# A change to a kernel

A Trainium2 kernel in raw Bass. Each change is traced through the code before it is run; then its result is given, and at the end why.

## The inputs

From the reference program:

~~~python
D_MODEL = 2048
BATCH = 1
SEQ = 256
DEPTH = 2
MIX_WIDTH = D_MODEL
HEAD_DIM = 128
ATTN_WIDTH = MIX_WIDTH // 2
N_HEADS = ATTN_WIDTH // HEAD_DIM
POOL_WIDTH = MIX_WIDTH - ATTN_WIDTH
POOL_WINDOWS = (2, 4, 8, 16)
N_POOL_GROUPS = len(POOL_WINDOWS)
POOL_GROUP = POOL_WIDTH // N_POOL_GROUPS
IN_WIDTH = 3 * ATTN_WIDTH + POOL_WIDTH
DILATED_CONFIGS = ((128, 1), (512, 4), (2048, 16))
Q_BLOCK = 64
ROPE_DIM = HEAD_DIM // 4
ROPE_THETA = 500000.0
D_FF = 4 * D_MODEL
EPS = 1e-6
NEG_BIG = -1e30
kernel_name = "hybrid_dilated_attn_multiscale_pool_encoder"
_drawn_inputs = setup_inputs
def setup_inputs(seed: int = 0) -> dict:
    key = jax.random.key(seed)
    ks = jax.random.split(key, 16)
    f32 = jnp.float32
    def gain(k, n):
        return 1.0 + 0.05 * jax.random.normal(k, (DEPTH, n), f32)
    x = jax.random.normal(ks[0], (BATCH, SEQ, D_MODEL), f32)
    positions = jnp.broadcast_to(jnp.arange(SEQ, dtype=jnp.int32), (BATCH, SEQ))
    return {
        "x": x,
        "positions": positions,
        "g_mix_pre": gain(ks[1], D_MODEL),
        "w_in": jax.random.normal(ks[2], (DEPTH, D_MODEL, IN_WIDTH), f32) * D_MODEL ** -0.5,
        "g_attn_out": gain(ks[3], ATTN_WIDTH),
        "w_pool": jax.random.normal(ks[4], (DEPTH, N_POOL_GROUPS, POOL_GROUP, POOL_GROUP), f32) * POOL_GROUP ** -0.5,
        "pool_scale": 1.0 + 0.1 * jax.random.normal(ks[5], (DEPTH, POOL_WIDTH), f32),
        "g_pool_out": gain(ks[6], POOL_WIDTH),
        "w_out": jax.random.normal(ks[7], (DEPTH, MIX_WIDTH, D_MODEL), f32) * MIX_WIDTH ** -0.5,
        "g_mix_post": gain(ks[8], D_MODEL),
        "g_ffn_pre": gain(ks[9], D_MODEL),
        "w_up": jax.random.normal(ks[10], (DEPTH, D_MODEL, D_FF), f32) * D_MODEL ** -0.5,
        "w_down": jax.random.normal(ks[11], (DEPTH, D_FF, D_MODEL), f32) * D_FF ** -0.5,
        "g_ffn_post": gain(ks[12], D_MODEL),
    }
def setup_inputs(seed=0):
    import zlib
    import numpy as np
    out = dict(_drawn_inputs(seed))
    spreads = {}
    factors = {}
    for name, (base, spread) in spreads.items():
        noise = np.random.default_rng([zlib.crc32(name.encode()), seed]).standard_normal(out[name].shape)
        drawn = base * np.exp(spread * noise) if base else spread * noise
        out[name] = __import__('jax').numpy.asarray(drawn.astype(out[name].dtype))
    for name, factor in factors.items():
        out[name] = (out[name] * factor).astype(out[name].dtype)
    return out
~~~

## The kernel

This version passes the check below. Parts that the changes do not touch are left out, as marked.

~~~python
import numpy as np
import concourse.bass as bass
from concourse import mybir
F32 = mybir.dt.float32
F32R = mybir.dt.float32r
I32 = mybir.dt.int32
ALU = mybir.AluOpType
ACT = mybir.ActivationFunctionType
AX = mybir.AxisListType
P = 128
D = 2048
SEQ = 256
# ... lines 13 to 18 left out
D_FF = 4 * D
# ... lines 20 to 23 left out
CH = 512
KT = D // P
PAIRS = 4
FF_GROUPS = D_FF // D
UNITS_A = 8
CHUNKS = D // CH
HU_B1 = 2 * UNITS_A
HU_B2 = HU_B1 + CHUNKS
HU_F = HU_B2 + CHUNKS
HU_GROUP = 4 * CHUNKS
# ... lines 34 to 36 left out
ACC_F = ACC_B2 + CHUNKS
# ... lines 38 to 50 left out
COL_X1, COL_P, COL_A, COL_POST1, COL_X2, COL_POST2 = 0, 2, 4, 6, 8, 10
# ... lines 52 to 58 left out
POST_LAYER = 14
POST_SLOT = {(1, 0, 3): 0, (1, 1, 2): 1, (1, 1, 3): 0, (0, 0, 3): 0, (0, 1, 3): 1}
LAST_LAYER = 2
EDGE = max(WINDOWS) // 2
RING = 2 * PAIRS
RAW = PAIRS
XG_SLOTS = 2
T_INIT = POST_LAYER // 2
# ... lines 67 to 72 stand in the diff
    m, e = np.frexp(v)
    return float(np.ldexp(np.trunc(np.ldexp(m, bits)), int(e) - bits))
def build(nc, x_in, positions, g_mix_pre, w_in, g_attn_out, w_pool, pool_scale, g_pool_out,
          w_out, g_mix_post, g_ffn_pre, w_up, w_down, g_ffn_post, out):
    top = [((nc.sbuf_base + 31) // 32) * 32]
    def region(nbytes):
        at = top[0]
        top[0] += (nbytes + 31) // 32 * 32
        assert top[0] <= nc.sbuf_usable_end, top[0]
        return at
    def at(name, shape, dtype, offset):
        return nc.alloc_sbuf_tensor_at(name, shape, dtype, offset=offset)
    def own(name, shape, dtype=F32):
        return at(name, shape, dtype, region(4 * int(np.prod(shape[1:]))))
    x = own("x", [P, T, D])
    raw = own("raw", [P, RAW, 2 * CH])
    w_hi = own("w_hi", [P, RING, 2 * CH], F32R)
    w_lo = own("w_lo", [P, RING, 2 * CH], F32R)
# ... lines 91 to 100 left out
    f_hi = at("f_hi", [P, KT, SEQ], F32R, r_f)
    f_lo = at("f_lo", [P, KT, SEQ], F32R, r_f + 4 * KT * SEQ)
# ... lines 103 to 110 left out
    y_sum = at("y_sum", [P, 2 * SEQ], F32, r_f + 4 * KT * SEQ + 16 * SEQ)
    r_acc = region(4 * T * D)
    acc = at("acc", [P, T, D], F32, r_acc)
    pooled_all = at("pooled_all", [P, 2 * len(WINDOWS), SEQ], F32, r_acc)
    pooled_hi = at("pooled_hi", [P, 2 * len(WINDOWS), SEQ], F32R, r_acc)
    tmp_i = at("tmp_i", [P, T, SEQ], I32, r_acc + 4 * D)
    tmp = [at(f"tmp{n}", [P, T, SEQ], F32, r_acc + 4 * D + 2048 * (n + 1)) for n in range(3)]
    r_qkv = region(4 * 6 * T * CH)
    assert r_qkv == r_acc + 4 * T * D
    proj = at("proj", [P, UNITS_A, T, CH], F32, r_acc + 4 * D)
    r_pooled = r_acc + 4 * D + 4 * 6 * T * CH
    pooled = at("pooled", [P, 2 * len(WINDOWS), SEQ], F32, r_pooled)
    pooled_lo = at("pooled_lo", [P, 2 * len(WINDOWS), SEQ], F32R, r_pooled)
    junk = at("junk", [P, CH], F32, r_qkv + 4 * T * CH)
    h_f = at("h_f", [P, T, 4, P], F32, r_qkv + 8 * T * CH)
    act_f = at("act_f", [P, T, CH], F32, r_qkv)
    r_post = region(4 * D)
    post_row = at("post_row", [P, D], F32, r_post)
    w_pool_s = at("w_pool_s", [P, len(WINDOWS) * 2, GROUP], F32, r_post)
# ... lines 130 to 135 stand in the diff
    rows_mix = at("rows_mix", [2 * KT, P], F32, r_f)
    rows_others = at("rows_others", [5 * KT, P], F32, r_f + 4 * P)
    gains_d = own("gains_d", [P, 2, DEPTH + 1, KT])
    gains_half = own("gains_half", [P, 3, DEPTH + 1, KT // 2])
    gain = own("gain", [P, G_LAYER])
    cos_t = own("cos_t", [P, T, ROPE // 2])
    sin_t = own("sin_t", [P, T, ROPE // 2])
# ... lines 143 to 146 left out
    rstd = own("rstd", [P, 12])
# ... lines 148 to 158 left out
    acc_pair = [nc.alloc_psum_tensor(f"acc_pair{t}", [P, 2, CH], F32) for t in range(T)]
    acc_bank = [pair[:, 0, :] for pair in acc_pair]
    s_bank = [pair[:, 1, :] for pair in acc_pair]
    t_bank = [nc.alloc_psum_tensor(f"t_bank{n}", [P, CH], F32) for n in range(2)]
    o_bank = nc.alloc_psum_tensor("o_bank", [P, CH], F32)
    ssa_bank = nc.alloc_psum_tensor("ssa_bank", [P, CH], F32)
    sem = nc.alloc_semaphore
    gains_loaded, others_loaded, pos_loaded = (sem("gains_loaded"), sem("others_loaded"),
                                               sem("pos_loaded"))
    ones_made, warm_done = sem("ones_made"), sem("warm_done")
    x_loaded = [sem(f"x_loaded{n}") for n in range(2 * CHUNKS)]
    raw_loaded = [sem(f"raw_loaded{p}") for p in range(RAW)]
    raw_used, h_f_ready = sem("raw_used"), sem("h_f_ready")
    pool_w_loaded = sem("pool_w_loaded")
    post_row_loaded = sem("post_row_loaded")
    stored = sem("stored")
    hi_made, lo_made, w_used = sem("hi_made"), sem("lo_made"), sem("w_used")
    acc_done = sem("acc_done")
    acc_free = [sem(f"acc_free{t}") for t in range(T)]
    tb_done = [sem(f"tb_done{n}") for n in range(2)]
    tb_free = [sem(f"tb_free{n}") for n in range(2)]
    x_ready, xg_ready = sem("x_ready"), sem("xg_ready")
    st_hi, st_lo = sem("st_hi"), sem("st_lo")
    h_hi_made, h_lo_made = sem("h_hi_made"), sem("h_lo_made")
    sq_done, mean_ready, rstd_ready = sem("sq_done"), sem("mean_ready"), sem("rstd_ready")
# ... lines 184 to 189 stand in the diff
    ident_made, table_step, count_ready, bias_ready = (sem("ident_made"), sem("table_step"),
                                                      sem("count_ready"), sem("bias_ready"))
    angle_ready, rope_table_ready = sem("angle_ready"), sem("rope_table_ready")
    row_done, row_ready = sem("row_done"), sem("row_ready")
    pooled_made, pooled_hi_made = sem("pooled_made"), sem("pooled_hi_made")
    wp_hi_made = sem("wp_hi_made")
    u_step, pooled_ready, y_done = sem("u_step"), sem("pooled_ready"), sem("y_done")
    y_squared, y_hi_made, y_lo_made = sem("y_squared"), sem("y_hi_made"), sem("y_lo_made")
    y_summed, ssy_done = sem("y_summed"), sem("ssy_done")
    rope_step = sem("rope_step")
    qk_hi_made = sem("qk_hi_made")
    s_done, score_ready, max_ready = sem("s_done"), sem("score_ready"), sem("max_ready")
    exp_done, rden_ready, prob_ready = sem("exp_done"), sem("rden_ready"), sem("prob_ready")
    o_done, o_squared, o_summed = sem("o_done"), sem("o_squared"), sem("o_summed")
    ssa_done = sem("ssa_done")
    def h_cols(t):
        return slice(t * P, (t + 1) * P)
    def c_cols(c):
        return slice(c * CH, (c + 1) * CH)
    def halves(row):
        return row.rearrange("p (a n) -> p a n", a=2)
    def in_turn(row):
        return row.rearrange("p (a n) -> p n a", a=2)
    def put_back(row):
        return row.rearrange("p (n a) -> p a n", a=2)
    ld = bass.ds
# ... lines 216 to 221 left out
    def result_stands(eng, t, result, hu):
        if t == 0:
            eng.wait_ge(acc_done, result + 1)
        else:
            eng.wait_ge(w_used, RING + PAIRS * hu + PAIRS)
    with nc.Block() as block:
        @block.sync
        def _(sp):
            x_rows = x_in[0].rearrange("(t p) d -> t p d", p=P)
            def load_x(t, c):
                sp.dma_start(x[:, t, c_cols(c)], x_rows[t][:, c_cols(c)]
                             ).then_inc(x_loaded[t * CHUNKS + c], 16)
            def load_half(w, l, row, col, hu, which=range(PAIRS)):
                for p in which:
                    sp.wait_ge(lo_made, hu * PAIRS + p + 1)
                    src = w[ld(l, 1), ld(row + p * 2 * P, 2 * P), ld(col, CH)]
                    sp.dma_start(raw[:, p, :].rearrange("p (k c) -> p k c", k=2),
                                 src.rearrange("a (k p) c -> p (a k) c", p=P)
                                 ).then_inc(raw_loaded[p], 16)
            def load_unit(w, l, row, col, hu):
                load_half(w, l, row, col, hu)
                load_half(w, l, row + HALF_W, col, hu + 1)
            def load_post_row(g, l):
                src = g[ld(l, 1), :].to_broadcast([P, D])
                sp.dma_start(post_row[:, :], src).then_inc(post_row_loaded, 16)
            def load_wide(l, g, j, hu):
# ... lines 248 to 254 stand in the diff
                hu = l * HU_LAYER + HU_F + g * HU_GROUP
                with sp.Fori(0, CHUNKS) as u:
                    load_unit(w_up, l, 0, g * D + u * CH, hu + u * 2)
                load_wide(l, g, 0, hu + 2 * CHUNKS)
                if not last:
                    load_wide(l, g, 1, hu + 2 * CHUNKS + PAIR_HALVES)
                    return
                with sp.Fori(2, CHUNKS) as c:
                    load_unit(w_down, l, g * D, c * CH, hu + 2 * CHUNKS + c * 2)
# ... lines 264 to 274 left out
            sp.wait_ge(raw_used, 1)
# ... lines 276 to 285 left out
            for l in range(DEPTH):
# ... lines 287 to 290 left out
                sp.wait_ge(acc_done, l * ACC_LAYER + 1)
                sp.wait_ge(post_ready, T_INIT + l * POST_LAYER)
                if l > 0:
                    sp.wait_ge(last_ready, l * LAST_LAYER)
                sp.dma_start(w_pool_s[:, :, :],
                             w_pool[ld(l, 1)].rearrange("a g (c p) d -> p (a g c) d", p=P)
                             ).then_inc(pool_w_loaded, 16)
                load_unit(w_in, l, 0, 3 * HALF_W + CH, hu + 4)
                with sp.Fori(1, 6) as u:
                    load_unit(w_in, l, 0, u * CH, hu + 4 + u * 2)
                sp.wait_ge(pooled_ready, l * 8 + 8)
                load_post_row(g_mix_post, l)
                with sp.Fori(0, CHUNKS) as c:
                    load_half(w_out, l, HALF_W, c * CH, hu + HU_B1 + c)
                with sp.Fori(0, CHUNKS) as c:
# ... lines 306 to 314 stand in the diff
                for c in range(CHUNKS):
                    sp.wait_ge(x_ready, 16 * DEPTH + t * CHUNKS + c + 1)
                    sp.dma_start(out_rows[t][:, c_cols(c)], x[:, t, c_cols(c)]).then_inc(stored, 16)
            sp.wait_ge(stored, 16 * T * CHUNKS)
        @block.tensor
        def _(pe):
            def pair(t, p, hu, half, hi, lo, k0, bank, first, last, result):
                slot = half * PAIRS + p
                begin, end = first and p == 0, last and p == PAIRS - 1
                if begin:
                    pe.wait_ge(acc_free[t], result + 1)
                if t == 0:
                    pe.wait_ge(lo_made, hu * PAIRS + p + 1 + RAW)
                for k in range(2):
                    kt = k0 + 2 * p + k
                    xh, xl = hi[:, kt, h_cols(t)], lo[:, kt, h_cols(t)]
                    wh = in_turn(w_hi[:, slot, c_cols(k)])
                    wl = in_turn(w_lo[:, slot, c_cols(k)])
                    pe.matmul(bank[:, :], xh, wh, start=begin and k == 0, stop=False)
                    pe.matmul(bank[:, :], xh, wl, start=False, stop=False)
                    mm = pe.matmul(bank[:, :], xl, wh, start=False, stop=end and k == 1)
                if t == 1:
                    mm.then_inc(w_used, 1)
                elif end:
                    mm.then_inc(acc_done, 1)
# ... lines 340 to 347 left out
            def turned_unit(hu, result, before=None):
                for n in range(4):
                    b, half = n % 2, n // 2
                    if half == 0:
                        pe.wait_ge(acc_free[b], result + 1)
                    for p in range(PAIRS):
                        slot = half * PAIRS + p
                        if before is not None:
                            before(n, p)
                        if b == 0:
                            pe.wait_ge(lo_made, (hu + half) * PAIRS + p + 1 + RAW)
# ... lines 359 to 364 left out
                        for m, k, col in places:
                            x_hi = h_both[:, 2 * slot + k, 0, :]
                            mm = pe.matmul(acc_pair[b][:, m, 0:SEQ], w_lo[:, slot, col:col + P],
                                           x_hi.rearrange("p (a n) -> p n a", a=2),
                                           start=False, stop=(slot, k) == (7, 1))
                        if b == 1:
                            mm.then_inc(w_used, 1)
                    if (b, half) == (0, 1):
                        mm.then_inc(acc_done, 1)
# ... lines 374 to 417 left out
            def first_slot(t, k):
                mm = pe.matmul(acc_bank[t][:, :], h_f[:, t, k, :], in_turn(raw[:, 0, c_cols(k)]),
# ... lines 420 to 451 left out
            for l in range(DEPTH):
# ... lines 453 to 457 left out
                def spread_rstd(n, p):
                    if (n, p) == (0, 2):
                        pe.wait_ge(rstd_ready, T + l * RS_LAYER + RS_X1 + T)
                        for t in range(T):
                            mm = pe.matmul(o_bank[:, h_cols(t)],
# ... lines 463 to 469 left out
                def pool_out(g):
# ... lines 471 to 473 left out
                    for m in range(2):
                        for ct in range(2):
                            out_m = s_bank[g % 2][:, m * SEQ:(m + 1) * SEQ]
                            wh, wl = (part[:, 2 * g + ct, m * P:(m + 1) * P] for part in (wp_hi, wp_lo))
# ... lines 478 to 480 left out
                            mm = pe.matmul(out_m, wh, pl, start=False, stop=ct == 1)
                    mm.then_inc(y_done, 1)
                def sum_y():
                    pe.wait_ge(y_summed, l * 4 + 4)
                    for t in range(T):
                        for m in range(2):
                            mm = pe.matmul(ssa_bank[:, T + t:T + t + 1],
# ... lines 488 to 503 left out
                def scores(c):
                    for e in range(2):
# ... lines 506 to 510 left out
                        for t in range(T):
# ... lines 512 to 516 left out
                            mm = pe.matmul(out_t, ql, kh, start=False, stop=True)
# ... lines 518 to 529 left out
                def mix_values(c):
                    if c == 0:
                        for t in range(T):
                            pe.wait_ge(acc_free[t], a0 + 8 + 1)
# ... lines 534 to 536 left out
                    for e in range(2):
                        h = 2 * c + e
                        pe.wait_ge(tb_free[e], l * 8 + 2 * c + 2)
                        for kt in range(T):
                            mm = pe.matmul(o_bank[:, e * SEQ:(e + 1) * SEQ],
                                           proj[:, 6 + h // 4, kt, h_cols(h % 4)],
                                           probs_t[:, e, kt, :], start=kt == 0, stop=kt == 1)
                    mm.then_inc(o_done, 1)
# ... lines 545 to 574 left out
                for c0 in range(0, CHUNKS, 2):
                    for t in range(T):
                        for c in (c0, c0 + 1):
                            for p in range(PAIRS):
# ... lines 579 to 585 left out
                                if (c, t, p) == (0, 0, 0):
                                    pe.wait_ge(o_summed, l * 4 + 4)
                                    for tt in range(T):
                                        for e in range(2):
                                            o = e * SEQ + tt * P
                                            mm = pe.matmul(ssa_bank[:, tt:tt + 1],
                                                           o_sqsum[:, o:o + P], ones[:, :],
                                                           start=e == 0, stop=e == 1)
                                    mm.then_inc(ssa_done, 1)
                                if (c, t, p) == (2, 1, 3):
                                    h_turns(l, 1, (0, 1))
                                if (c, t) == (3, 1) and p in (1, 2):
                                    h_turns(l, 1, (p + 1,))
                def turn_f(t):
                    pe.wait_ge(f_ready, l * 32 + t + 1)
                    for j in range(4):
# ... lines 602 to 626 stand in the diff
                                    mm.then_inc(acc_done, 1)
                                elif i == SLOTS - 1:
                                    mm.then_inc(third_done, 1)
                def group(g, first, last):
                    hu = hu0 + HU_F + g * HU_GROUP
                    r = a0 + ACC_F + g * (2 * CHUNKS)
                    if first:
# ... lines 634 to 637 left out
                                turn_f(0)
                        unit(hu, r, h_hi, h_lo, up_first, True)
                        def up_second(n, p):
                            if (n, p) == (1, 2):
                                turn_f(1)
                        turned_unit(hu + 2, r + 1, up_second)
                    with pe.Fori(2 if first else 0, CHUNKS) as u:
# ... lines 645 to 650 stand in the diff
                        unit(hu + HU_GROUP - 4, r + 2 * CHUNKS - 2, f_hi, f_lo)
                        unit(hu + HU_GROUP - 2, r + 2 * CHUNKS - 1, f_hi, f_lo, down_last, True)
                    else:
                        down_wide(g, 1, hu + 2 * CHUNKS + PAIR_HALVES, r + CHUNKS + 2)
                group(0, True, False)
                with pe.Fori(1, FF_GROUPS - 1) as g:
                    group(g, False, False)
                group(FF_GROUPS - 1, False, True)
        @block.scalar
        def _(act):
            def split_hi(hu, half, which=range(PAIRS)):
                for p in which:
                    act.wait_ge(raw_loaded[p], hu * 16 + 16)
                    act.wait_ge(w_used, hu * PAIRS + p + 1)
                    act.copy(w_hi[:, half * PAIRS + p, :], raw[:, p, :]).then_inc(hi_made, 1)
            def h_hi_pair(bank, g, dst):
# ... lines 667 to 671 left out
            def stationary_hi(i, dst, slot, k):
                act.wait_ge(xg_ready, i + 1)
                act.copy(dst, xg[:, slot, :].rearrange("p (k n) -> p k n", k=k)).then_inc(st_hi, 1)
# ... lines 675 to 691 left out
            def activate(l, t):
                result_stands(act, t, l * ACC_LAYER + ACC_F, l * HU_LAYER + HU_F + 1)
                act.activation(halves(act_f[:, t, :]), put_back(acc_bank[t]), ACT.Relu
                               ).then_inc(acc_free[t], 1)
                act.wait_ge(acc_free[t], 1 + l * ACC_LAYER + ACC_F + 1)
# ... lines 697 to 708 left out
            def take_proj(l, u, t):
                act.wait_ge(rstd_ready, T + l * RS_LAYER + RS_X1 + t + 1)
                result_stands(act, t, l * ACC_LAYER + u, l * HU_LAYER + u * 2 + 1)
                act.mul(halves(proj_out(u, t)), put_back(acc_bank[t]), rstd[:, COL_X1 + t:COL_X1 + t + 1]
                        ).then_inc(acc_free[t], 1)
# ... lines 714 to 751 left out
            for l in range(DEPTH):
# ... lines 753 to 840 left out
                def take_mix(t, c):
                    act.wait_ge(rstd_ready, T + l * RS_LAYER + RS_P + 1)
                    result_stands(act, t, a0 + ACC_B1 + c, hu0 + HU_B1 + c)
                    act.mul(halves(acc[:, t, c_cols(c)]), put_back(acc_bank[t]),
                            rstd[:, COL_P + t:COL_P + t + 1]).then_inc(acc_free[t], 1)
                for c in range(CHUNKS):
# ... lines 847 to 851 left out
                    act.activation(o_sq[:, :], o_bank[:, :], ACT.Square).then_inc(o_squared, 1)
# ... lines 853 to 864 left out
                def post_square(base, n, result, t, c):
                    act.wait_ge(acc_free[t], 1 + result + 1)
                    act.wait_ge(sq_done, l * SQ_LAYER + base + n)
                    act.activation(junk[:, :], acc[:, t, ld(c * CH, CH)], ACT.Square,
                                   accum_out=ss_post[:, t, ld(c, 1)]).then_inc(sq_done, 1)
# ... lines 870 to 877 left out
                hu_f = hu0 + HU_F
# ... lines 879 to 887 left out
                split_hi(hu_f + 1, 1, (0,))
                def f_chunk_hi(t):
                    act.wait_ge(tb_done[t], l * TB_LAYER + TB_F + 1)
                    act.copy(f_out(f_hi, 0, t), t_bank[t][:, :].rearrange("p (k n) -> p k n", k=4)
                             ).then_inc(fhi_made, 1)
                def turned_hi(g, u, b):
                    act.wait_ge(f_ready, l * 32 + g * 8 + u * 2 + b + 1)
# ... lines 895 to 905 stand in the diff
                        h_first_unit(l, 1, hu)
                        split_hi(hu + 2, 0)
                        f_chunk_hi(0)
                        split_hi(hu + 3, 1, (0, 1, 2))
                        activate(l, 1)
                        split_hi(hu + 3, 1, (3,))
                        f_chunk_hi(1)
                        for u in range(1, CHUNKS):
                            if u > 1:
# ... lines 915 to 926 stand in the diff
                            post_square(SQ_F, ff_order(t, c), r + c, t, c)
                    c = 2
                    split_hi(hu + 8 + c * 2 + 2, 0)
                    post_square(SQ_F, c * 2, r + c, 0, c)
                    split_hi(hu + 8 + c * 2 + 3, 1)
                    post_square(SQ_F, c * 2 + 1, r + c, 1, c)
                    c = CHUNKS - 1
                    post_square(SQ_F, 2 * c, r + c, 0, c)
                    if l < DEPTH - 1:
                        split_hi(hu + HU_GROUP, 0, (0, 1, 2))
                        act.wait_ge(gain_ready, 4 + 2 * l + 2)
                        h_chunks(l + 1, 0, (0, 1))
                        split_hi(hu + HU_GROUP, 0, (3,))
                        h_chunks(l + 1, 0, (2,))
                    post_square(SQ_F, 2 * c + 1, r + c, 1, c)
                    if l < DEPTH - 1:
                        split_hi(hu + HU_GROUP + 1, 1, (0,))
# ... lines 944 to 950 left out
        def _(dve):
            def split_lo(hu, half, which=range(PAIRS)):
                for p in which:
                    dve.wait_ge(hi_made, hu * PAIRS + p + 1)
                    slot = half * PAIRS + p
                    dve.tensor_tensor(w_lo[:, slot, :], raw[:, p, :],
                                      w_hi[:, slot, :].bitcast(F32), ALU.subtract
                                      ).then_inc(lo_made, 1)
# ... lines 959 to 968 left out
            def add_posts(l, h, which):
                for i in which:
# ... lines 971 to 973 left out
                    part = acc[:, t, c_cols(c)]
                    if (h, t, c) in POST_SLOT:
                        part = xg[:, POST_SLOT[h, t, c], :]
                    if (t, c) == (0, CHUNKS - 1):
                        dve.wait_ge(last_ready, l * LAST_LAYER + h)
                    elif (l, i) == (DEPTH, 2 * CHUNKS - 1):
                        dve.wait_ge(last_ready, l * LAST_LAYER + 1)
                    else:
                        dve.wait_ge(post_ready, l * POST_LAYER + h * T_INIT
                                    + post_order(h, t, c) + 1)
                    dve.scalar_tensor_tensor(x[:, t, c_cols(c)], part,
                                             rstd[:, col:col + 1], x[:, t, c_cols(c)],
                                             ALU.mult, ALU.add).then_inc(x_ready, 1)
            def last_gain(l, h, t, result):
                c = CHUNKS - 1
                dve.wait_ge(post_row_loaded, l * 32 + 16 * (2 - h))
                dve.wait_ge(acc_free[t], 1 + result + 1)
                dve.tensor_tensor(xg[:, POST_SLOT[h, t, c], :], acc[:, t, c_cols(c)],
                                  post_row[:, c_cols(c)], ALU.mult).then_inc(last_ready, 1)
            def h_chunks(l, h, which):
                for i in which:
                    t, c = i // CHUNKS, i % CHUNKS
                    g = (G_MIX, G_FFN)[h] + 4 * c
                    for n in range(2):
                        dve.wait_ge(h_hi_made, h_pair(l, h, i) + 2)
                        for j in (2 * n, 2 * n + 1):
                            lo = dve.scalar_tensor_tensor(
# ... lines 1001 to 1005 left out
            def squares(l, which):
                for c in which:
# ... lines 1008 to 1013 left out
                    part = x[:, 1, c_cols(c)]
# ... lines 1015 to 1059 left out
            def h_chunk(t, c):
                for n in range(2):
                    dve.wait_ge(h_hi_made, 2 * (2 * c + t) + 2)
                    for j in (2 * n, 2 * n + 1):
                        g = G_MIX + 4 * c + j
                        lo = dve.scalar_tensor_tensor(
# ... lines 1066 to 1120 left out
            for l in range(DEPTH):
# ... lines 1122 to 1151 left out
                def pool_rows(g):
# ... lines 1153 to 1166 left out
                    part = pooled_all[:, 2 * g:2 * g + 2, :]
# ... lines 1168 to 1223 left out
                def y_rest(g):
                    dve.wait_ge(y_hi_made, l * 4 + g + 1)
                    for m in range(2):
                        col = G_POOL + 2 * g + m
                        lo = dve.scalar_tensor_tensor(
# ... lines 1229 to 1301 left out
                def mixed(t, c):
                    result_stands(dve, t, a0 + ACC_B2 + c, hu0 + HU_B2 + c)
                    dst = halves(acc[:, t, c_cols(c)])
# ... lines 1305 to 1312 left out
                dve.tensor_scalar(mean_sq[:, COL_A:COL_A + 2], ssa_bank[:, 0:2],
                                  1.0 / HALF_W, EPS, ALU.mult, ALU.add).then_inc(mean_ready, 1)
# ... lines 1315 to 1336 left out
                def f_chunk_lo(t):
                    dve.wait_ge(fhi_made, l * 32 + t + 1)
                    dve.tensor_tensor(f_out(f_lo, 0, t),
                                      t_bank[t][:, :].rearrange("p (k n) -> p k n", k=4),
                                      f_out(f_hi, 0, t).bitcast(F32), ALU.subtract
                                      ).then_inc(flo_made, 1)
                def turned_square(g, u, b):
# ... lines 1344 to 1346 left out
                    dve.tensor_reduce(act_f[:, b, :].rearrange("p (k a n) -> p k a n", k=2, a=2),
                                      acc_pair[b][:, :, :].rearrange("p k (s n a) -> p k a n s",
                                                                     s=2, a=2),
                                      AX.X, ALU.add).then_inc(acc_free[b], 1)
                    dve.wait_ge(acc_free[b], 1 + a0 + ACC_F + g * 8 + u + 1)
                    dve.scalar_tensor_tensor(z, z, 0.0, z, ALU.max, ALU.mult
                                             ).then_inc(f_ready, 1)
                def turned_lo(g, u, b):
                    dve.wait_ge(fhi_made, l * 32 + g * 8 + u * 2 + b + 1)
                    dve.tensor_tensor(f_part(f_lo, u, b),
                                      act_f[:, b, :].rearrange("p (k n) -> p k n", k=2),
                                      f_part(f_hi, u, b).bitcast(F32), ALU.subtract
                                      ).then_inc(flo_made, 1)
                def down_sum(g, c, t, first, bank):
                    dst = halves(acc[:, t, ld(c * CH, CH)])
                    over_mean = rstd[:, COL_X2 + t:COL_X2 + t + 1]
                    if first:
                        dve.tensor_scalar(dst, put_back(bank), over_mean, None, ALU.mult
                                          ).then_inc(acc_free[t], 1)
                    else:
                        dve.scalar_tensor_tensor(dst, put_back(bank), over_mean, dst,
                                                 ALU.mult, ALU.add).then_inc(acc_free[t], 1)
                def narrow_sum(g, c, t):
                    result_stands(dve, t, a0 + ACC_F + g * 8 + CHUNKS + c,
                                  hu0 + HU_F + g * HU_GROUP + 2 * CHUNKS + c * 2 + 1)
                    down_sum(g, c, t, False, acc_bank[t])
                def wide_sums(g, j, first):
                    result = a0 + ACC_F + g * 8 + CHUNKS + 2 * j
                    hu = hu0 + HU_F + g * HU_GROUP + 2 * CHUNKS + PAIR_HALVES * j
                    for t in range(T):
                        for c in range(2):
                            if t == 0:
                                dve.wait_ge(acc_done, result + c + 1)
                            elif c == 0:
                                dve.wait_ge(third_done, wide_done(l, g, j))
# ... lines 1382 to 1407 stand in the diff
                        f_chunk_lo(0)
                        split_lo(hu + 3, 1)
                        f_chunk_lo(1)
# ... lines 1411 to 1421 stand in the diff
                    c = 2
                    split_lo(hu + 8 + c * 2 + 2, 0)
                    narrow_sum(g, c, 0)
                    split_lo(hu + 8 + c * 2 + 3, 1, (0, 1))
                    narrow_sum(g, c, 1)
                    split_lo(hu + 8 + c * 2 + 3, 1, (2, 3))
                    c = CHUNKS - 1
                    for src, at_col in ((gains_d, G_MIX), (gains_half, G_ATTN)):
                        n = src.shape[1] * src.shape[3]
                        dve.tensor_copy(gain[:, at_col:at_col + n],
                                        src[:, :, ld(l + 1, 1), :].rearrange("p y a k -> p (y a) k")
# ... lines 1433 to 1455 left out
        def _(pool):
            def stationary_lo(i, hi, lo, slot, k):
                pool.wait_ge(st_hi, i + 1)
                pool.tensor_tensor(lo, xg[:, slot, :].rearrange("p (k n) -> p k n", k=k),
                                   hi.bitcast(F32), ALU.subtract).then_inc(st_lo, 1)
# ... lines 1461 to 1468 left out
            def post_gain(l, h, t, c):
                pool.wait_ge(sq_done, l * SQ_LAYER + (SQ_F, SQ_B2)[h]
                             + (ff_order, mix_order)[h](t, c) + 1)
                part = acc[:, t, c_cols(c)]
                pool.tensor_tensor(part, part, post_row[:, c_cols(c)], ALU.mult
                                   ).then_inc(post_ready, 1)
            def side_gain(h, t, c, result):
                pool.wait_ge(acc_free[t], 1 + result + 1)
                pool.tensor_tensor(xg[:, POST_SLOT[h, t, c], :], acc[:, t, c_cols(c)],
                                   post_row[:, c_cols(c)], ALU.mult).then_inc(post_ready, 1)
            pool.sem_inc(st_lo, XG_SLOTS)
            pool.sem_inc(rstd_ready, T)
            pool.sem_inc(post_ready, T_INIT)
# ... lines 1482 to 1493 left out
            def rope_tables():
# ... lines 1495 to 1507 left out
                for unit in (2.0 ** 20, 2.0 ** 9):
# ... lines 1509 to 1513 left out
                    part = whole - round(whole)
# ... lines 1515 to 1621 left out
~~~

## The check

Each version is built for the chip and then run in the instruction-level simulator with its race detector on. The run must end, and the outputs must be finite and agree with the reference within bounds. A version can fail by a data race, a semaphore race, a deadlock, NaN or inf, wrong values, a read of memory that it has not written, or a refusal by the build. The simulator fills memory that was never written with NaN and refuses most reads of bytes that still belong to an earlier tile. The race detector takes semaphore waits and drains, with what follows from them, as order. Queue order serves between TensorE's matmuls and transposes, except in the row-tile case below; on another engine it does not order a compute instruction's write after an earlier compute instruction's read, whatever the distance. It also counts as data races, when nothing orders them, two engines on one PSUM bank and 32-partition quadrant, reads included; two matmuls from different row tiles of one tiling mode into one bank and quadrant; and two Pool instructions in which different Q7 cores both read or both write the same 16 partitions, the cores being counted from each operand's start partition. A wait on an engine's compute instruction covers its earlier compute instructions. Most reads of SBUF or PSUM bytes last written under another tensor's name are refused, padding included.

## Change 1, to the kernel above

~~~diff
--- before.py
+++ after.py
@@ -67,6 +67,10 @@
 SLOTS = 2 * RING
 PAIR_HALVES = SLOTS // PAIRS
 WIDE_LAYER = 2 * FF_GROUPS - 1
+SEVEN_AT = (0, RING)
+K_ORDER = ((4, 5, 0, 1, 2, 3, 8, 9, 6, 7, 10, 11, 12, 13, 14, 15), tuple(range(2 * RING)))
+def seven_no(l, g, n):
+    return (l * FF_GROUPS + g) * len(SEVEN_AT) + n
 def wide_done(l, g, j):
     return l * WIDE_LAYER + g * 2 + j + 1
 def trunc_bits(v, bits):
@@ -130,6 +134,14 @@
     r_xg = region(4 * XG_SLOTS * CH)
     xg = at("xg", [P, XG_SLOTS, CH], F32, r_xg)
     rope_tmp = at("rope_tmp", [P, 4, 4, 4, ROPE // 2], F32, r_xg)
+    q_sum = at("q_sum", [P, 4, CH], F32, r_post)
+    t_hi = at("t_hi", [P, 3, CH], F32R, r_qkv + 12 * CH)
+    t_sum = at("t_sum", [P, 3, CH], F32, r_qkv + 24 * CH)
+    t_lo = at("t_lo", [P, 3, CH], F32R, r_qkv + 24 * CH)
+    s_hi = [at("s_hi0", [P, 4, P], F32R, r_qkv + 36 * CH), at("s_hi1", [P, 4, P], F32R, r_qkv + 44 * CH)]
+    r_s = (r_qkv + 40 * CH, r_xg)
+    s_sum = [at(f"s_sum{n}", [P, 4, P], F32, r_s[n]) for n in range(2)]
+    s_lo = [at(f"s_lo{n}", [P, 4, P], F32R, r_s[n]) for n in range(2)]
     ident = own("ident", [P, P])
     bias = own("bias", [P, T, SEQ])
     over_count = own("over_count", [P, len(WINDOWS), SEQ])
@@ -184,6 +196,10 @@
     x_squared = sem("x_squared")
     post_ready, last_ready = sem("post_ready"), sem("last_ready")
     third_done = sem("third_done")
+    s_step, s_hi_made, s_lo_made = sem("s_step"), sem("s_hi_made"), sem("s_lo_made")
+    t_step, t_third = sem("t_step"), sem("t_third")
+    t_hi_made, t_lo_made, t_used = sem("t_hi_made"), sem("t_lo_made"), sem("t_used")
+    p_free, q_step = sem("p_free"), sem("q_step")
     f_ready, fhi_made, flo_made = sem("f_ready"), sem("fhi_made"), sem("flo_made")
     setup_done, gains_turned, gains_ready, gain_ready = (sem("setup_done"), sem("gains_turned"),
                                                          sem("gains_ready"), sem("gain_ready"))
@@ -248,7 +264,7 @@
                 for i in range(SLOTS):
                     p = i % PAIRS
                     sp.wait_ge(lo_made, (hu + i // PAIRS) * PAIRS + p + 1)
-                    src = w_down[ld(l, 1), ld(g * D + i * P, P), ld(j * 2 * CH, 2 * CH)]
+                    src = w_down[ld(l, 1), ld(g * D + K_ORDER[j][i] * P, P), ld(j * 2 * CH, 2 * CH)]
                     sp.dma_start(raw[:, p, :], src.rearrange("a p c -> p (a c)")
                                  ).then_inc(raw_loaded[p], 16)
             def load_group(l, g, last=False):
@@ -306,9 +322,6 @@
                     load_half(w_out, l, 0, c * CH, hu + HU_B2 + c)
                 with sp.Fori(0, FF_GROUPS - 1) as g:
                     load_group(l, g)
-                sp.wait_ge(post_ready, T_INIT + l * POST_LAYER + POST_LAYER // 2)
-                sp.wait_ge(last_ready, l * LAST_LAYER + 1)
-                load_post_row(g_ffn_post, l)
                 load_group(l, FF_GROUPS - 1, True)
             out_rows = out[0].rearrange("(t p) d -> t p d", p=P)
             for t in range(T):
@@ -602,25 +615,60 @@
                         tr = pe.transpose(t_bank[t][:, h_cols(j)], act_f[:, t, h_cols(j)],
                                           ident[:, :])
                     tr.then_inc(tb_done[t], 1)
+                def three(bank, xh, xl, wh, wl, start, stop):
+                    pe.matmul(bank, xh, in_turn(wh), start=start, stop=False)
+                    pe.matmul(bank, xh, in_turn(wl), start=False, stop=False)
+                    return pe.matmul(bank, xl, in_turn(wh), start=False, stop=stop)
+                def seven(g, n, hu, result):
+                    i = SEVEN_AT[n]
+                    no, s0, s1 = seven_no(l, g, n), i % RING, i % RING + 1
+                    k0, k1 = K_ORDER[0][i], K_ORDER[0][i + 1]
+                    first, last = n == 0, n == len(SEVEN_AT) - 1
+                    left, right = c_cols(0), c_cols(1)
+                    early, late = h_cols(0), h_cols(1)
+                    sh, sl = s_hi[n], s_lo[n]
+                    pe.wait_ge(flo_made, l * 32 + g * 8 + k1 // 2 + 1)
+                    pe.wait_ge(s_lo_made, no + 1)
+                    pe.wait_ge(lo_made, (hu + i // PAIRS) * PAIRS + 2 + RAW)
+                    pe.wait_ge(t_lo_made, no + 1)
+                    if first and not (isinstance(g, int) and l + g == 0):
+                        pe.wait_ge(p_free, 4 * (l * FF_GROUPS + g))
+                    three(t_bank[1][:, :], sh[:, 0, :], sl[:, 0, :], t_hi[:, 0, :], t_lo[:, 0, :],
+                          first, last)
+                    three(o_bank[:, :], sh[:, 1, :], sl[:, 1, :], t_hi[:, 1, :], t_lo[:, 1, :],
+                          first, last)
+                    three(ssa_bank[:, :], sh[:, 2, :], sl[:, 2, :], w_hi[:, s0, right],
+                          w_lo[:, s0, right], first, last)
+                    three(t_bank[0][:, :], f_hi[:, k0, early], f_lo[:, k0, early], w_hi[:, s0, left],
+                          w_lo[:, s0, left], first, last).then_inc(w_used, 1)
+                    if first:
+                        pe.wait_ge(acc_free[0], result + 1)
+                    three(acc_pair[0][:, 0, :], f_hi[:, k1, early], f_lo[:, k1, early],
+                          w_hi[:, s1, left], w_lo[:, s1, left], first, False)
+                    three(acc_pair[0][:, 1, :], sh[:, 3, :], sl[:, 3, :], w_hi[:, s1, right],
+                          w_lo[:, s1, right], first, False).then_inc(w_used, 1)
+                    if first:
+                        pe.wait_ge(acc_free[1], result + 1)
+                    three(acc_pair[1][:, 0, :], f_hi[:, k1, late], f_lo[:, k1, late],
+                          t_hi[:, 2, :], t_lo[:, 2, :], first, False).then_inc(t_used, 1)
                 def down_wide(g, j, hu, result):
                     for i in range(SLOTS):
-                        slot = i % RING
+                        slot, kt = i % RING, K_ORDER[j][i]
+                        if j == 0 and i in SEVEN_AT:
+                            seven(g, SEVEN_AT.index(i), hu, result)
+                        if j == 0 and i - i % 2 in SEVEN_AT:
+                            continue
                         pe.wait_ge(lo_made, (hu + i // PAIRS) * PAIRS + i % PAIRS + 1 + RAW)
                         if j == 0:
-                            pe.wait_ge(flo_made, l * 32 + g * 8 + i // 2 + 1)
+                            pe.wait_ge(flo_made, l * 32 + g * 8 + kt // 2 + 1)
                         for t in range(T):
-                            xh, xl = f_hi[:, i, h_cols(t)], f_lo[:, i, h_cols(t)]
                             for c in range(2):
-                                if i == 0 and j == 0 and c == 0:
-                                    pe.wait_ge(acc_free[t], result + 1)
-                                if i == 0 and j == 1:
+                                if i == 0:
                                     pe.wait_ge(acc_free[t], result + c)
-                                bank = acc_pair[t][:, c, :]
-                                wh = in_turn(w_hi[:, slot, c_cols(c)])
-                                wl = in_turn(w_lo[:, slot, c_cols(c)])
-                                pe.matmul(bank, xh, wh, start=i == 0, stop=False)
-                                pe.matmul(bank, xh, wl, start=False, stop=False)
-                                mm = pe.matmul(bank, xl, wh, start=False, stop=i == SLOTS - 1)
+                                begin = i == 0 if j else i == 2 and (t, c) == (1, 1)
+                                mm = three(acc_pair[t][:, c, :], f_hi[:, kt, h_cols(t)],
+                                           f_lo[:, kt, h_cols(t)], w_hi[:, slot, c_cols(c)],
+                                           w_lo[:, slot, c_cols(c)], begin, i == SLOTS - 1)
                                 if (t, c) == (1, 1):
                                     mm.then_inc(w_used, 1)
                                 elif i == SLOTS - 1 and t == 0:
@@ -645,6 +693,7 @@
                         turned_unit(hu + u * 2, r + u)
                     def down_last(n, p):
                         if (n, p) in ((2, 3), (3, 2), (3, 3)) and l < DEPTH - 1:
+                            pe.wait_ge(p_free, 4 * FF_GROUPS * (l + 1))
                             h_turns(l + 1, 0, (0, 1) if n == 2 else (p,))
                     down_wide(g, 0, hu + 2 * CHUNKS, r + CHUNKS)
                     if last:
@@ -895,11 +944,27 @@
                     act.copy(f_part(f_hi, u, b),
                              act_f[:, b, :].rearrange("p (k n) -> p k n", k=2)
                              ).then_inc(fhi_made, 1)
+                def s_rest(g, n):
+                    act.wait_ge(s_step, 4 * seven_no(l, g, n) + 4)
+                    act.copy(s_hi[n][:, :, :], s_sum[n][:, :, :]).then_inc(s_hi_made, 1)
+                def seven_hi(g, n, hu):
+                    act.wait_ge(t_third, seven_no(l, g, n) + 1)
+                    split_hi(hu, 0, (0, 1))
+                    act.wait_ge(t_step, 3 * seven_no(l, g, n) + 3)
+                    act.copy(t_hi[:, :, :], t_sum[:, :, :]).then_inc(t_hi_made, 1)
+                    split_hi(hu, 0, (2, 3))
                 def turned_unit(g, u, hu):
-                    split_hi(hu + 2, 0)
+                    if u == CHUNKS - 1:
+                        seven_hi(g, 0, hu + 2)
+                    else:
+                        split_hi(hu + 2, 0)
                     turned_hi(g, u, 0)
+                    if u == 1:
+                        s_rest(g, 0)
                     split_hi(hu + 3, 1)
                     turned_hi(g, u, 1)
+                    if u == 1:
+                        s_rest(g, 1)
                 def group(g, first, last):
                     hu = hu0 + HU_F + g * HU_GROUP
                     if first:
@@ -915,12 +980,16 @@
                                 h_squares(l, 1, u - 2)
                             turned_unit(g, u, hu + u * 2)
                     else:
-                        with act.Fori(0, CHUNKS) as u:
+                        for u in range(CHUNKS):
                             turned_unit(g, u, hu + u * 2)
-                    for n in range(PAIR_HALVES if last else 2 * PAIR_HALVES):
+                    seven_hi(g, 1, hu + 10)
+                    for n in range(1, PAIR_HALVES if last else 2 * PAIR_HALVES):
                         split_hi(hu + 8 + n + 2, n % 2)
                     if not last:
                         return
+                    act.wait_ge(q_step, 8 * (l + 1))
+                    act.dma_start(post_row[:, :], g_ffn_post[ld(l, 1), :].to_broadcast([P, D])
+                                  ).then_inc(post_row_loaded, 16)
                     r = a0 + ACC_F + g * 8 + CHUNKS
                     for c in range(2):
                         for t in range(T):
@@ -1382,26 +1451,115 @@
                             else:
                                 dve.wait_ge(w_used, RING + PAIRS * (hu + PAIR_HALVES))
                             down_sum(g, 2 * j + c, t, first, acc_pair[t][:, c, :])
-                def wide_pair(g, j, first):
+                def s_sums(g, n):
+                    no = 4 * seven_no(l, g, n)
+                    z = act_f[:, n, :].rearrange("p (k n) -> p k n", k=2)
+                    out = s_sum[n]
+                    dve.tensor_tensor(out[:, 0, :], z[:, 0, h_cols(1)], z[:, 1, h_cols(1)], ALU.add
+                                      ).then_inc(s_step, 1)
+                    dve.tensor_tensor(out[:, 2, :], z[:, 0, h_cols(0)], z[:, 0, h_cols(1)],
+                                      ALU.subtract).then_inc(s_step, 1)
+                    dve.wait_ge(s_step, no + 2)
+                    dve.tensor_tensor(out[:, 1, :], out[:, 0, :], z[:, 0, h_cols(0)], ALU.subtract
+                                      ).then_inc(s_step, 1)
+                    dve.wait_ge(s_step, no + 3)
+                    dve.tensor_tensor(out[:, 3, :], z[:, 1, h_cols(0)], out[:, 1, :], ALU.subtract
+                                      ).then_inc(s_step, 1)
+                def s_rest(g, n):
+                    dve.wait_ge(s_hi_made, seven_no(l, g, n) + 1)
+                    dve.tensor_tensor(s_lo[n][:, :, :], s_sum[n][:, :, :],
+                                      s_hi[n][:, :, :].bitcast(F32), ALU.subtract
+                                      ).then_inc(s_lo_made, 1)
+                def seven_lo(g, n, hu):
+                    no = seven_no(l, g, n)
+                    top_l, top_r = raw[:, 0, c_cols(0)], raw[:, 0, c_cols(1)]
+                    low_l, low_r = raw[:, 1, c_cols(0)], raw[:, 1, c_cols(1)]
+                    if not (isinstance(g, int) and l + g + n == 0):
+                        dve.wait_ge(t_used, no)
+                    dve.wait_ge(raw_loaded[0], hu * 16 + 16)
+                    dve.tensor_tensor(t_sum[:, 0, :], top_r, top_l, ALU.subtract
+                                      ).then_inc(t_step, 1)
+                    dve.wait_ge(raw_loaded[1], hu * 16 + 16)
+                    dve.tensor_tensor(top_r, low_r, top_r, ALU.subtract).then_inc(t_third, 1)
+                    dve.wait_ge(t_step, 3 * no + 1)
+                    dve.tensor_tensor(t_sum[:, 1, :], low_r, t_sum[:, 0, :], ALU.subtract
+                                      ).then_inc(t_step, 1)
+                    dve.wait_ge(t_step, 3 * no + 2)
+                    dve.tensor_tensor(t_sum[:, 2, :], low_l, t_sum[:, 1, :], ALU.subtract
+                                      ).then_inc(t_step, 1)
+                    split_lo(hu, 0, (0, 1))
+                    dve.wait_ge(t_hi_made, no + 1)
+                    dve.tensor_tensor(t_lo[:, :, :], t_sum[:, :, :], t_hi[:, :, :].bitcast(F32),
+                                      ALU.subtract).then_inc(t_lo_made, 1)
+                    split_lo(hu, 0, (2, 3))
+                def p_sums(g, first):
+                    dve.wait_ge(w_used, RING + PAIRS * (hu0 + HU_F + g * HU_GROUP + 10) + 1)
+                    for k, bank in enumerate((t_bank[0], t_bank[1], o_bank, ssa_bank)):
+                        dst = halves(q_sum[:, k, :])
+                        if first:
+                            dve.tensor_copy(dst, put_back(bank[:, :])).then_inc(p_free, 1)
+                        else:
+                            dve.tensor_tensor(dst, put_back(bank[:, :]), dst, ALU.add
+                                              ).then_inc(p_free, 1)
+                def combine():
+                    q1, q5, q6, q7 = (q_sum[:, k, :] for k in range(4))
+                    dve.wait_ge(p_free, 4 * FF_GROUPS * (l + 1))
+                    def into(t, c, part):
+                        dst = acc[:, t, c_cols(c)]
+                        dve.scalar_tensor_tensor(dst, part, rstd[:, COL_X2 + t:COL_X2 + t + 1], dst,
+                                                 ALU.mult, ALU.add).then_inc(q_step, 1)
+                    dve.tensor_tensor(q6, q6, q1, ALU.add).then_inc(q_step, 1)
+                    into(0, 0, q1)
+                    dve.wait_ge(q_step, 8 * l + 1)
+                    dve.tensor_tensor(q7, q7, q6, ALU.add).then_inc(q_step, 1)
+                    dve.tensor_tensor(q6, q6, q5, ALU.add).then_inc(q_step, 1)
+                    dve.wait_ge(q_step, 8 * l + 3)
+                    into(1, 0, q7)
+                    dve.tensor_tensor(q5, q5, q7, ALU.add).then_inc(q_step, 1)
+                    into(0, 1, q6)
+                    dve.wait_ge(q_step, 8 * l + 6)
+                    into(1, 1, q5)
+                    dve.wait_ge(q_step, 8 * l + 8)
+                def wide_pair(g, j, first, last=False):
                     hu = hu0 + HU_F + g * HU_GROUP + 2 * CHUNKS + PAIR_HALVES * j
-                    for n in range(PAIR_HALVES - 1):
-                        split_lo(hu + n + 2, n % 2)
+                    if j == 0:
+                        seven_lo(g, 1, hu + 2)
+                        split_lo(hu + 3, 1)
+                        split_lo(hu + 4, 0, (0, 1))
+                        p_sums(g, first)
+                        split_lo(hu + 4, 0, (2, 3))
+                        if last:
+                            combine()
+                    else:
+                        for n in range(PAIR_HALVES - 1):
+                            split_lo(hu + n + 2, n % 2)
                     split_lo(hu + PAIR_HALVES + 1, 1, (0, 1))
                     wide_sums(g, j, first)
                     split_lo(hu + PAIR_HALVES + 1, 1, (2, 3))
                 def group(g, first, last):
                     hu = hu0 + HU_F + g * HU_GROUP
                     def turned_unit(u):
-                        split_lo(hu + u * 2 + 2, 0)
+                        if u == CHUNKS - 1:
+                            seven_lo(g, 0, hu + u * 2 + 2)
+                        else:
+                            split_lo(hu + u * 2 + 2, 0)
+                        if u == 2:
+                            s_rest(g, 1)
                         if first and u > 1:
                             mean_x(l, 1, u - 2)
                         turned_square(g, u, 0)
                         split_lo(hu + u * 2 + 3, 1, (0,))
                         turned_lo(g, u, 0)
+                        if u == 1:
+                            s_sums(g, 0)
                         split_lo(hu + u * 2 + 3, 1, (1, 2))
+                        if u == 1:
+                            s_rest(g, 0)
                         turned_square(g, u, 1)
                         split_lo(hu + u * 2 + 3, 1, (3,))
                         turned_lo(g, u, 1)
+                        if u == 1:
+                            s_sums(g, 1)
                     if first:
                         h_first_unit(l, 1, hu)
                         split_lo(hu + 2, 0)
@@ -1411,11 +1569,11 @@
                         for u in range(1, CHUNKS):
                             turned_unit(u)
                     else:
-                        with dve.Fori(0, CHUNKS) as u:
+                        for u in range(CHUNKS):
                             turned_unit(u)
                     if first:
                         dve.wait_ge(rstd_ready, T + l * RS_LAYER + RS_X2 + T)
-                    wide_pair(g, 0, first)
+                    wide_pair(g, 0, first, last)
                     if not last:
                         wide_pair(g, 1, first)
                         return
~~~

### Trace

1. The diff by hunk:
 - Constants: `SEVEN_AT = (0, 8)`, `K_ORDER`, and the counter `seven_no`.
 - Tensors: `q_sum` on `r_post`; `t_hi`, `t_sum`/`t_lo`, `s_hi`, `s_sum`/`s_lo` inside `r_qkv` and `r_xg`.
 - Ten new semaphores.
 - SP: `w_down` row order for j = 0; the FFN `post_row` load leaves SP.
 - PE: `three`, `seven`, a reordered `down_wide`; a `p_free` wait before `h_turns`.
 - ACT: `s_rest`, `seven_hi`, static unit loops, the `post_row` DMA.
 - DVE: `s_sums`, `s_rest`, `seven_lo`, `p_sums`, `combine`, a changed `wide_pair`.

2. Placement. With CH = 512 and T = 2, `r_qkv` holds 48·CH bytes. `act_f` is 0..8·CH, `junk` 8..12, `t_hi` 12..24, `t_sum`/`t_lo` 24..36, `s_hi0` 36..40, `s_sum0`/`s_lo0` 40..44, `s_hi1` 44..48. All fit without overlap among them. `h_f` covers 16..24; its shown reader is `first_slot`, and its writers are left out. `q_sum` is 8192 bytes, equal to `4 * D`. `s_sum1` is 2048 bytes inside `xg`'s 4096. No region grows.

3. Algebra. Let A11, A12 be early tokens at k0, k1, and A21, A22 late ones. `out[0]` = A21+A22, `out[2]` = A11−A21, `out[1]` = out0−A11, `out[3]` = A12−out1. On the weights, `t_sum0` = B12−B11, `top_r` becomes B22−B12, `t_sum1` = B22−t0, `t_sum2` = B21−t1. These are Winograd's operands, the last with its sign turned so that it adds to C21. `combine` forms q6 = P6+P1, q7 = P7+q6, q6 += P5, q5 += q7, giving C12, C21 and C22 their shared parts. Bank (1,1) receives no direct product and opens at i = 2 through `begin`. The values are right if ordering holds.

4. K order. `K_ORDER[0]` puts tiles 4, 5 at i = 0, 1 and tiles 6, 7 at i = 8, 9. `s_sums(g, 0)` at u = 1 reads `act_f[:, 0]`, tiles 4, 5; n = 1 reads tiles 6, 7. `seven` waits `flo_made` at 5//2+1 = 3, then 7//2+1 = 4. In group 0 counts 1 and 2 are the two halves of tiles 0..3, so the later reads of tiles 0..3 are also covered. SP loads with the same table.

5. PE banks. In group 0 `t_bank` was last read by `f_chunk_hi` and `f_chunk_lo`; `flo_made` ≥ 3 covers both, since DVE waited on `fhi_made`. Later groups wait `p_free` at 4·(4l+g), the four copies of each preceding group. `acc_pair` is guarded by `acc_free` at `result + 1`. `down_last` waits for all 16 drains of a layer before its transposes. This closes.

6. Does `p_sums` read too soon? It waits `w_used` at RING + 4·(base+10) + 1, the increment for slot i = 8. That increment is on the P1 product of n = 1, after P5, P6 and P7. The Trainium skill's TensorE page says matmuls complete in program order, so all four banks stand. Only `acc_pair` is touched later.

7. Is there a cycle? Before `p_sums`, DVE splits half base+12 slots 0, 1, whose ACT copies need `w_used` for i = 8, 9. `seven(n=1)` gives both and waits on no current `p_free`. `t_used` for n = 1 is number 1 in group 0, given by `seven(n=0)`, whose inputs are already made. No cycle appears.

8. `post_row` and `q_sum`. DVE waits for the mix `post_ready` counts in `add_posts` before the first `p_sums`, so Pool's reads of `post_row` precede the first `tensor_copy` into `q_sum`. ACT's DMA waits `q_step` 8(l+1), after every `combine` instruction. `post_row_loaded` gets 16 from SP and then 16 from ACT per layer, the second after DVE has waited on the first. This closes.

9. Reuse of `act_f` and the S buffers. `s_sums(g, 0)` reads `act_f[:, 0]`; before u = 2 rewrites it, DVE's `s_rest(g, 0)` waits `s_hi_made`, which follows ACT's wait for `s_step` 4no+4. `s_rest(g, 1)` is placed before `turned_square(g, 2, 0)` likewise. Those write-after-read cases have a semaphore path. The S and T buffers are rewritten after `w_used` or `t_used` waits.

10. Now `seven_lo`, first trip, l = g = n = 0. `dve.tensor_tensor(t_sum[:, 0, :], top_r, top_l, ALU.subtract)` reads `raw[:, 0, 512:1024]` and increments `t_step` to 1. Next comes `dve.wait_ge(raw_loaded[1], hu * 16 + 16)`, satisfied by a DMA. Then `dve.tensor_tensor(top_r, low_r, top_r, ALU.subtract)` writes the same `raw[:, 0, 512:1024]`. The wait `t_step` ≥ 3·no+1 comes only after this write. Does the DMA wait order the two? SP's load into raw slot 1 waits on `lo_made` for the preceding split of slot 1, which precedes the `t_sum0` read and says nothing of its completion. The write therefore follows an earlier DVE read of the same bytes with queue order alone. The check states that, off TensorE, queue order does not order a write after an earlier read, whatever the distance. The pair is therefore unordered, and every `seven_lo` call has it.

11. Is there any other path, for instance ACT's? ACT waits `t_third`, the increment on the write itself, so it comes afterwards. None closes the pair.

12. `combine` for l = 0: q_step 1 is q6+=q1, 2 is `into(0, 0, q1)`. After the wait for 1, number 3 is `tensor_tensor(q7, q7, q6)`, which reads q6, and number 4 `tensor_tensor(q6, q6, q5)` writes q6 at once with no wait. After the wait for 3, number 6 writes q5, which number 4 read; a wait for 3 does not cover 4. Both are the same kind of unordered write after read.

13. ACT against the raw rewrite: `seven_hi` waits `t_third` before copying raw slots 0 and 1, and `split_lo` reads raw after `hi_made`. SP reloads the slot after `lo_made`, whose instruction follows all the T reads. These cross-engine edges hold.

14. Weighing: placement, algebra, counts, bank drains and progress close. The in-place rewrite of `top_r` in `seven_lo` is met first, in layer 0 group 0; the q6 and q5 rewrites come at the layer's last group. On data the result would probably be right, but the detector should report unordered accesses. The forecast is a data race on `raw` slot 0 on the Vector engine.

Verdict before the run: it fails with a data race (chance of passing: 20 in 100).

### Result

The version deadlocked.

~~~text
DeadlockException: Deadlock detected!
simulate(): machine quiescent with 55 timeline(s) still parked — deadlock:
  core 0 I-10074: parked on SemWait { wait: SyncWait { sync_type: semaphore, id: 145, ant_name: Some("s_step"), wait_mode: sem_ge_imm, wait_value: Some(4), wait_reg: None }, receive_overhead_ns: 8 }
  core 0 I-13275: parked on SemWait { wait: SyncWait { sync_type: semaphore, id: 122, ant_name: Some("hi_made"), wait_mode: sem_ge_imm, wait_value: Some(117), wait_reg: None }, receive_overhead_ns: 7 }
  core 0 I-16183: parked on SemWait { wait: SyncWait { sync_type: semaphore, id: 139, ant_name: Some("mean_ready"), wait_mode: sem_ge_imm, wait_value: Some(7), wait_reg: None }, receive_overhead_ns: 35 }
[cut]
~~~

## Trying a fix

`s_step` ≥ 4 is the Scalar engine's `s_rest(0, 0)` in layer 0. `hi_made` ≥ 117 = 29·4 + 0 + 1 is the Vector engine's split of half 29 = HU_F + 2 + 3, slot 0, with HU_F = 24 and u = 1. The change put `s_rest(g, 0)` before `split_hi(hu + 3, 1)`; Vector reaches `s_sums(g, 0)` only after `split_lo(hu + 3, 1, (0,))`. Each waits for the other. `mean_ready` is likely downstream; the rest is cut. The Scalar copy must follow slot 0's split; after the whole split keeps the old order. Behind the deadlock stand unordered Vector accesses: steps 10 and 12 name the rewrites of `top_r`, q6 and q5, and `into(0, 1, q6)` also reads q6 unwaited. Waits at those writes order them.

~~~diff
--- before.py
+++ after.py
@@ -960,7 +960,7 @@
                         split_hi(hu + 2, 0)
                     turned_hi(g, u, 0)
+                    split_hi(hu + 3, 1)
                     if u == 1:
                         s_rest(g, 0)
-                    split_hi(hu + 3, 1)
                     turned_hi(g, u, 1)
                     if u == 1:
@@ -1481,6 +1481,6 @@
                                       ).then_inc(t_step, 1)
                     dve.wait_ge(raw_loaded[1], hu * 16 + 16)
+                    dve.wait_ge(t_step, 3 * no + 1)
                     dve.tensor_tensor(top_r, low_r, top_r, ALU.subtract).then_inc(t_third, 1)
-                    dve.wait_ge(t_step, 3 * no + 1)
                     dve.tensor_tensor(t_sum[:, 1, :], low_r, t_sum[:, 0, :], ALU.subtract
                                       ).then_inc(t_step, 1)
@@ -1513,6 +1513,7 @@
                     dve.wait_ge(q_step, 8 * l + 1)
                     dve.tensor_tensor(q7, q7, q6, ALU.add).then_inc(q_step, 1)
+                    dve.wait_ge(q_step, 8 * l + 3)
                     dve.tensor_tensor(q6, q6, q5, ALU.add).then_inc(q_step, 1)
-                    dve.wait_ge(q_step, 8 * l + 3)
+                    dve.wait_ge(q_step, 8 * l + 4)
                     into(1, 0, q7)
                     dve.tensor_tensor(q5, q5, q7, ALU.add).then_inc(q_step, 1)
~~~

The split of half `hu + 3` needs only loads and weight uses already in train, so Vector passes slot 0, forms the sums and frees `s_rest(g, 0)`. The added order rests on Vector's own earlier increments, `t_step` and `q_step`, whose totals stay the same, so no new cycle arises. What remains is risk from left-out lines: earlier users of the shared `r_qkv`, `xg` and PSUM bytes, where a hidden race could still show. A pass is more likely than not. Chance of passing: 73 in 100.

The patched version passed the check.

The run confirms that moving Scalar's `s_rest(g, 0)` ends the deadlock; the patched version was not run on a chip. "The Scalar copy must follow slot 0's split" is too strong: putting both `turned_lo(g, u, 0)` and `s_sums(g, 0)` before Vector's `split_lo(hu + u * 2 + 3, 1, (0,))` would also break the cycle, since Scalar's `turned_hi(g, u, 0)` already stands before its `s_rest(g, 0)`. The patch cures it, placing that copy behind all four splits. The waits at `top_r` and in `combine` were not tested alone, so no run shows their need.

## Why change 1 failed

An engine's stream stops at an unmet wait, so work placed behind that wait cannot supply what the other engine needs to meet it. The rule follows from the code. Before the change, Scalar went from `turned_hi(g, u, 0)` straight to `split_hi(hu + 3, 1)`. The Trainium skill's page on debugging hangs lists unsatisfiable semaphore waits as a cause of kernel hangs, so a chip would hang too.

The trace in hindsight. Step 7 went wrong. It asked about a cycle only around `seven` and concluded "No cycle appears". Step 9 quoted both sides of the S handshake, but checked only buffer reuse. Neither laid the two engines' orders for unit 1 side by side. Step 14's statement that progress closes repeats the error of step 7.

Step 10 called the `top_r` rewrite unordered in every call, and step 14 let that decide the forecast. Step 14 was also wrong that this rewrite "is met first": in group 0 Vector reaches `seven_lo` only at u = 3, behind the deadlock at u = 1. The failing run stopped on the deadlock and reported no race there, and the patched version had already added a wait. A race there, and at step 12's q6 and q5 rewrites, therefore remains an argument from the printed rule that no run has confirmed.

Step 12 was right that a wait for 3 does not cover number 4's read of q5. It missed another pair: `into(0, 1, q6)` reads number 4's result, and no wait in between covers number 4. The Trainium skill's VectorE page says that the pipeline drain alone does not make a same-engine read-after-write safe; in its measurements a semaphore removed the stale read, and so did one intervening Vector instruction, of which two stand here. The wait for `8 * l + 4` gives the order by semaphore.

To carry over. When a change puts a new two-engine handshake among existing steps, write both engines' instruction orders around it side by side and check that nothing needed to reach the increment stands behind the other engine's new wait.
